# A change to a kernel

A Trainium2 kernel in raw Bass. Each change is traced through the code before it is run; then its result is given, and at the end why.

## The inputs

From the reference program:

~~~python
D_MODEL = 1024
BATCH = 1
SEQ = 512
DEPTH = 2
FOX_HEADS = 8
FOX_HEAD_DIM = 64
DIFF_HEADS = 4
DIFF_HEAD_DIM = 64
DIFF_V_DIM = 2 * DIFF_HEAD_DIM
FOX_WIDTH = FOX_HEADS * FOX_HEAD_DIM
DIFF_WIDTH = DIFF_HEADS * DIFF_V_DIM
MIX_WIDTH = FOX_WIDTH + DIFF_WIDTH
D_FF = 2816
Q_BLOCK = 128
ROPE_THETA = 10000.0
NORM_EPS = 1e-5
FFN_RES_WEIGHT = 0.5
IN_SPLITS = [FOX_WIDTH, FOX_WIDTH, FOX_WIDTH, FOX_HEADS,
             2 * DIFF_HEADS * DIFF_HEAD_DIM, 2 * DIFF_HEADS * DIFF_HEAD_DIM, DIFF_WIDTH]
IN_COLS = int(sum(IN_SPLITS))
IN_OFFSETS = [int(v) for v in np.cumsum(IN_SPLITS)[:-1]]
CHUNK = 64
RMS_EPS = 1e-6
M_HEADS = 4
M_HEAD_DIM = D_MODEL // 4
M_WIDTH = M_HEADS * M_HEAD_DIM
CONV_K = 4
P_GROUPS = 4
P_WINDOWS = (2, 4, 8, 16)
P_GROUP_DIM = D_MODEL // 4
P_WIDTH = P_GROUPS * P_GROUP_DIM
A_IN = 3 * M_WIDTH + 2 * M_HEADS + 2 * P_WIDTH
A_OUT_IN = M_WIDTH + P_WIDTH
C_HEADS = 8
QK_NOPE = 128
QK_ROPE = 64
QK_HEAD = QK_NOPE + QK_ROPE
V_HEAD = 128
def setup_inputs(seed=0):
    out = dict(first_inputs(seed))
    for name, value in second_inputs(seed + 1).items():
        if name != "x":
            out[name + "_2"] = value
    return out
def setup_inputs(seed=0):
    import zlib
    import numpy as np
    out = dict(_drawn_inputs(seed))
    spreads = {}
    factors = {'ffn1_norm': 3.072,
     'lambda_q2': 3.473,
     'diff_subln': 2.718,
     'ffn2_norm': 4.394,
     'a_norm_g_2': 2.756,
     'a_conv_b_2': 2.892,
     'a_head_norm_g_2': 7.653,
     'a_skip_2': 8.0,
     'c_norm_g_2': 8.0,
     'c_q_norm_g_2': 8.0,
     'c_kv_norm_g_2': 8.0,
     'c_qn_g_2': 8.0,
     'c_kn_g_2': 8.0}
    for name, (base, spread) in spreads.items():
        noise = np.random.default_rng([zlib.crc32(name.encode()), seed]).standard_normal(out[name].shape)
        drawn = base * np.exp(spread * noise) if base else spread * noise
        out[name] = __import__('jax').numpy.asarray(drawn.astype(out[name].dtype))
    for name, factor in factors.items():
        out[name] = (out[name] * factor).astype(out[name].dtype)
    return out
~~~

## The kernel

This version passes the check below. Parts that the changes do not touch are left out, as marked.

~~~python
import math
from contextlib import ExitStack
import concourse.bass as bass
from concourse import mybir
P = 128
D = 1024
S = 512
KT = D // P
TB = S // P
DEPTH = 2
D_FF = 2816
FT = D_FF // P
# ... lines 13 to 23 left out
QT, KVT = Q_LORA // P, KV_LORA // P
# ... lines 25 to 52 left out
C_LATENT = [("cq", t) for t in range(QT)] + [("ckv", t) for t in range(KVT)] + [("kpe", 0)]
# ... lines 54 to 57 left out
FINAL = 3 * DEPTH
NORMS = FINAL + 2
# ... lines 60 to 73 left out
TAB = {"identity": 0, "ones": P, "causal_t": 2 * P, "select": 3 * P, "pool_head": (3 + M_HEADS) * P}
# ... lines 75 to 83 left out
def build(nc, x_in, stream, cols_in, tab_in, rope_in, pos_in, out):
    with ExitStack() as ctx:
        def sem(name):
            return ctx.enter_context(nc.semaphore(name))
# ... lines 88 to 114 left out
        sqsum = place("sqsum", [P, S])
        tmp = place("tmp", [P, 4, S])
        tmp_r = place("tmp_r", [P, 4, S], F32R, at=here[0] - 4 * 4 * S)
# ... lines 118 to 151 left out
        d_raw = place("d_raw", [P, DIFF_HEADS, S], at=O_AT + 4 * S * (KT + 4))
        cos_sin = place("cos_sin", [P, 2, S], at=O_AT + 2 * 4 * S * KT)
        gate_rows = place("gate_rows", [8, 3, S], at=O_AT + 4 * S * KT)
        negcum = place("negcum", [8, S])
        cum_part = place("cum_part", [8, S], BF16, at=O_AT)
        ones_r = place("ones_r", [P, P], F32R, at=arena_bytes - 5 * P)
        v_feat = sqsum
        bank = [ctx.enter_context(nc.psum_tensor(f"bank{b}", [P, S], F32)) for b in range(3)]
        score = ctx.enter_context(nc.psum_tensor("score", [P, 2, S], F32))
        flip_bank = ctx.enter_context(nc.psum_tensor("flip_bank", [P, 2, S], F32))
        bank += [score[:, 0, :], score[:, 1, :], flip_bank[:, 0, :], flip_bank[:, 1, :]]
        bank.append(ctx.enter_context(nc.psum_tensor("bank7", [P, S], F32)))
        identity = tab[:, 0:P]
        ones = tab[:, P:2 * P]
        def table(name, n=P):
            return tab[:, TAB[name]:TAB[name] + n]
        def table_b(name, n=P, h=0, rows=slice(0, P)):
            return tabb[rows, TABB[name] + n * h:TABB[name] + n * h + n]
        def col(name, i=0, rows=slice(0, P)):
            return cols[rows, COLS[name] + i:COLS[name] + i + 1]
        cols_in_sem, tables_in = sem("cols_in_sem"), sem("tables_in")
        tables_b_in = sem("tables_b_in")
        identity_in = sem("identity_in")
        x_in_sem = [sem(f"x_in{i}") for i in range(X_PARTS)]
        landed = [sem(f"landed{b}") for b in range(SLOTS)]
        hi_ready = sem("hi_ready")
        lo_ready = sem("lo_ready")
# ... lines 179 to 185 stand in the diff
        sd_ready = sem("sd_ready")
        final_sq_ready, final_ss, final_sum, factor_root, factor_inverse, factor_spread = (
            sem(n) for n in ("final_sq_ready", "final_ss", "final_sum", "factor_root", "factor_inverse", "factor_spread"))
        small_ready = sem("small_ready")
        lam_prod, lam_sum, lam_exp = sem("lam_prod"), sem("lam_sum"), sem("lam_exp")
        x_turned = sem("x_turned")
        up_evac = sem("up_evac")
        gate_silu = sem("gate_silu")
        prod_ready, hid_half, hid_ready = sem("prod_ready"), sem("hid_half"), sem("hid_ready")
        down_done = sem("down_done")
        in_evac = sem("in_evac")
        rope_in_sem = sem("rope_in_sem")
        rot_in = [sem("rot_in_q"), sem("rot_in_k")]
        rope_mul, rope_sum = sem("rope_mul"), sem("rope_sum")
        qk_half, qk_ready = sem("qk_half"), sem("qk_ready")
        v_turned, v_half, v_ready = (sem(n) for n in ("v_turned", "v_half", "v_ready"))
        g_step = sem("g_step")
        cum_ready = sem("cum_ready")
        scored, maxed, exped = sem("scored"), sem("maxed"), sem("exped")
        weighed, flipped, flip_half, flip_out = (sem(n) for n in ("weighed", "flipped", "flip_half", "flip_out"))
        mixed = sem("mixed")
        d_squared, d_split, d_ss, d_var_in, d_root, d_norm = (
            sem(n) for n in ("d_squared", "d_split", "d_ss", "d_var_in", "d_root", "d_norm"))
        od_half, od_ready, of_half, of_ready = (sem(n) for n in ("od_half", "od_ready", "of_half", "of_ready"))
        block = ctx.enter_context(nc.Block())
        half_gain = {0: "ffn1_norm0", 1: "mix_norm0", 2: "ffn2_norm0", 3: "ffn1_norm1", 4: "mix_norm1",
                     5: "ffn2_norm1", FINAL + 1: "c_norm"}
# ... lines 213 to 257 left out
        def norm_index(r):
            return r - 1 - (r > FINAL)
# ... lines 260 to 269 left out
            nc.scalar.wait_ge(landed[s], count(16 * (n // SLOTS + 1), it, 16))
            if n >= SLOTS:
                nc.scalar.wait_ge(unit_used, count(n - SLOTS + 1, it, SLOTS))
            nc.scalar.activation(w_hi[:, s, :], w_raw[:, s, :], ACT.Copy).then_inc(hi_ready, 1)
        def act_h_tile(r, m):
            nc.scalar.wait_ge(x_ready, x_count(r) + m + 1)
            if r != FINAL:
                if m >= 2:
                    nc.scalar.wait_ge(sq_added, KT * norm_index(r) + m - 1)
                nc.scalar.activation(tmp[:, m % 2, :], x[:, m, :], ACT.Square).then_inc(sq_ready, 1)
            nc.scalar.activation(h_hi[:, m, :], x[:, m, :], ACT.Copy, scale=gain(r, m)).then_inc(h_half, 1)
            if r == FINAL:
                nc.scalar.activation(final_sq[:, m, :], x[:, m, :], ACT.Square).then_inc(final_sq_ready, 1)
        def act_root(r):
            nc.scalar.wait_ge(ss_ready, norm_index(r) + 1)
            eps = small[:, 0:1] if r <= FINAL else small[:, 1:2]
            nc.scalar.activation(tmp[:, 2, :], bank[7][:, :], ACT.Sqrt, scale=1.0 / D, bias=eps).then_inc(sd_ready, 1)
        def pool_squares(r):
            for m in range(KT):
                nc.gpsimd.wait_ge(sq_ready, 8 * norm_index(r) + m + 1)
                if m == 0:
                    if r > 1:
                        nc.gpsimd.wait_ge(ss_ready, norm_index(r))
                    if r in (2, 5):
                        nc.gpsimd.wait_ge(cum_ready, r // 3 + 1)
                    nc.gpsimd.tensor_copy(sqsum[:, :], tmp[:, 0, :]).then_inc(sq_added, 1)
                else:
# ... lines 297 to 302 stand in the diff
            s = n % SLOTS
            nc.vector.wait_ge(hi_ready, count(n + 1, it, SLOTS))
            nc.vector.tensor_tensor(w_lo[:, s, :], w_raw[:, s, :], w_hi[:, s, :].bitcast(F32),
                                    ALU.subtract).then_inc(lo_ready, 1)
        def dve_cut_narrow(n, width):
            s = n % SLOTS
            raw = w_raw[:, s, :].rearrange("p (k c) -> p k c", k=KT)
            high = w_hi[:, s, :].rearrange("p (k c) -> p k c", k=KT)
            nc.vector.wait_ge(hi_ready, n + 1)
            nc.vector.tensor_tensor(high[:, :, 32:32 + width], raw[:, :, 0:width], high[:, :, 0:width].bitcast(F32),
                                    ALU.subtract).then_inc(lo_ready, 1)
        def dve_h_tile(r, m):
            nc.vector.wait_ge(h_half, KT * r + m + 1)
            nc.vector.scalar_tensor_tensor(out=h_lo[:, m, :], in0=x[:, m, :], scalar=gain(r, m),
                                           in1=h_hi[:, m, :].bitcast(F32), op0=ALU.mult,
                                           op1=ALU.subtract).then_inc(h_ready, 1)
        def dve_norm(r):
            nc.vector.wait_ge(sd_ready, norm_index(r) + 1)
            nc.vector.reciprocal(rstd[:, :], tmp[:, 2, :])
            nc.vector.drain()
        def pe_three(dst, whi, wlo, xhi, xlo, start, stop):
            nc.tensor.matmul(dst, whi, xhi, start=start, stop=False)
            nc.tensor.matmul(dst, whi, xlo, start=False, stop=False)
            return nc.tensor.matmul(dst, wlo, xhi, start=False, stop=stop)
        def pe_two(dst, w, xhi, xlo, start, stop):
            nc.tensor.matmul(dst, w, xhi, start=start, stop=False)
            return nc.tensor.matmul(dst, w, xlo, start=False, stop=stop)
        def pe_unit(n, it, dst, hi, lo, arrive=None):
            s = n % SLOTS
            nc.tensor.wait_ge(lo_ready, count(n + 1, it, SLOTS))
            for kt in range(8):
                if arrive:
                    arrive(kt)
                ins = pe_three(dst, w_hi[:, s, P * kt:P * kt + P], w_lo[:, s, P * kt:P * kt + P],
                            hi[:, kt, :], lo[:, kt, :], kt == 0, kt == 7)
            ins.then_inc(unit_used, 1)
# ... lines 339 to 346 stand in the diff
        @block.sync
        def _(sp):
            sp.dma_start(tab[:, 0:P], tab_in[:, 0:P]).then_inc(identity_in, 16)
            sp.dma_start(w_raw[:, 0, :], stream[0, :, :]).then_inc(landed[0], 16)
            x_rows = x_in.rearrange("(b p) d -> p b d", p=P)
            for i in range(X_PARTS):
                part = slice(D // X_PARTS * i, D // X_PARTS * (i + 1))
                sp.dma_start(x_tok[:, :, part], x_rows[:, :, part]).then_inc(x_in_sem[i], 16)
            sp.dma_start(w_raw[:, 1, :], stream[1, :, :]).then_inc(landed[1], 16)
            sp.dma_start(tab[:, P:NTAB], tab_in[:, P:NTAB]).then_inc(tables_in, 16)
            for n in range(2, SLOTS):
                sp.dma_start(w_raw[:, n, :], stream[n, :, :]).then_inc(landed[n], 16)
            sp.dma_start(tab_in_f32[:, :], tab_in[:, NTAB:]).then_inc(tables_b_in, 16)
            def loads(n0, first, rounds):
                with sp.Fori(first, rounds) as it:
                    for c in range(SLOTS):
                        s = (n0 + c) % SLOTS
                        sp.wait_ge(unit_used, it * SLOTS + (n0 + c - SLOTS + 1))
                        sp.dma_start(w_raw[:, s, :], stream[bass.ds(it * SLOTS + (n0 + c), 1), :, :]
                                     .rearrange("o p n -> p (o n)")).then_inc(landed[s], 16)
            def ffn(n0):
                loads(n0, 0 if n0 else 1, FFN_UNITS // SLOTS)
                for n in range(n0 + FFN_UNITS // SLOTS * SLOTS, n0 + FFN_UNITS):
                    load(sp, n, n)
            def rotate(layer, i):
                kind, g = MIX_ORDER[i]
                if kind not in ("q", "k") or not is_diff(g):
# ... lines 374 to 376 left out
                for q in range(4):
                    sp.dma_start(tmp[32 * q:32 * q + 32, 2 + j, :],
                                 tmp[32 * (q ^ 1):32 * (q ^ 1) + 32, j, :]).then_inc(rot_in[j], 16)
# ... lines 380 to 393 left out
        def _(pool):
            def rope_products(layer, kind, g):
# ... lines 396 to 398 left out
                nc.gpsimd.tensor_tensor(tmp[:, 2 + j, :], tmp[:, 2 + j, :], cos_sin[:, 1, :], ALU.mult)
                nc.gpsimd.tensor_tensor(tmp[:, j, :], tmp[:, j, :], cos_sin[:, 0, :],
                                        ALU.mult).then_inc(rope_mul, 1)
            def low_half(layer, kind, g):
                hi, lo = (q_hi, q_lo) if kind == "q" else (k_hi, k_lo)
                pool.wait_ge(qk_half, qk_count(layer, kind, g))
                nc.gpsimd.tensor_tensor(lo[:, g % 2, :], tmp[:, int(kind == "k"), :], hi[:, g % 2, :].bitcast(F32),
                                        ALU.subtract).then_inc(qk_ready, 1)
# ... lines 407 to 422 left out
        def _(act):
            def ffn(f, r, n0):
                def up(c, it):
                    if c >= 2 or it is not None or (r > 1 and c):
                        act_cut(n0 + c + 2, it)
                    j = 22 * f + c // 2 + 1
                    if c % 2 == 0:
                        act.wait_ge(up_evac, count(4 + UP_UNITS * f + c + 1, it, 4))
                        nc.scalar.activation(tmp[:, 1, :], tmp[:, 0, :], ACT.Silu).then_inc(gate_silu, 1)
                    else:
                        act.wait_ge(prod_ready, count(j, it, 2))
                        dst = hid_hi[:, c // 2, :] if it is None else \
                            hid_hi[:, bass.ds(it * 2 + c // 2, 1), :].rearrange("p o n -> p (o n)")
                        nc.scalar.activation(dst, tmp[:, 3, :], ACT.Copy).then_inc(hid_half, 1)
                for c in range(4):
                    up(c, None)
                with act.Fori(1, FT // 2) as it:
                    for c in range(4):
                        up(c, it)
# ... lines 442 to 454 left out
            def mixer(layer, r, n0):
# ... lines 456 to 467 left out
                def high_half(kind, g):
# ... lines 469 to 474 left out
                    nc.scalar.activation((q_hi if kind == "q" else k_hi)[:, g % 2, :], tmp[:, int(kind == "k"), :],
# ... lines 476 to 620 left out
        def _(dve):
# ... lines 622 to 629 left out
            def ffn(f, r, n0):
                def up(c, it):
                    if c >= 2 or it is not None or (r > 1 and c):
                        dve_cut(n0 + c + 2, it)
                    dve.wait_ge(unit_used, count(n0 + c + 1, it, SLOTS))
                    nc.vector.tensor_tensor(tmp[:, 2 * (c % 2), :], bank[c][:, :], rstd[:, :],
                                            ALU.mult).then_inc(up_evac, 1)
                    if c % 2:
                        j = 22 * f + c // 2 + 1
                        dve.drain()
                        dve.wait_ge(gate_silu, count(j, it, 2))
                        nc.vector.tensor_tensor(tmp[:, 3, :], tmp[:, 1, :], tmp[:, 2, :],
                                                ALU.mult).then_inc(prod_ready, 1)
                        dve.wait_ge(hid_half, count(j, it, 2))
                        if it is None:
                            hi, lo = hid_hi[:, c // 2, :], hid_lo[:, c // 2, :]
                        else:
                            tile = bass.ds(it * 2 + c // 2, 1)
                            hi = hid_hi[:, tile, :].rearrange("p o n -> p (o n)")
                            lo = hid_lo[:, tile, :].rearrange("p o n -> p (o n)")
                        nc.vector.tensor_tensor(lo, tmp[:, 3, :], hi.bitcast(F32), ALU.subtract).then_inc(hid_ready, 1)
                for c in range(4):
                    up(c, None)
                with dve.Fori(1, FT // 2) as it:
                    for c in range(4):
                        up(c, it)
# ... lines 656 to 668 left out
            def mixer(layer, r, n0):
                def evacuate(i):
# ... lines 671 to 682 left out
                    elif kind == "v":
# ... lines 684 to 686 left out
                    else:
# ... lines 688 to 690 left out
                        nc.vector.scalar_tensor_tensor(
                            out=tmp[:, j, :], in0=in_bank(kind)[:, :], scalar=1.0 if j else HEAD ** -0.5, in1=rstd[:, :],
                            op0=ALU.mult, op1=ALU.mult).then_inc(in_evac, 1)
                def gates_min():
                    dve.wait_ge(g_step, 3 * layer + 3)
                    nc.vector.scalar_tensor_tensor(out=gate_rows[:, 0, :], in0=gate_rows[:, 0, :], scalar=0.0,
                                                   in1=gate_rows[:, 1, :], op0=ALU.min, op1=ALU.subtract)
                def gates_sum():
                    dve.drain()
                    nc.vector.tensor_tensor_scan(negcum[:, :], gate_rows[:, 2, :], gate_rows[:, 0, :], 0.0, ALU.mult,
                                                 ALU.subtract)
                def gates_part(i):
                    dve.drain()
                    ins = nc.vector.tensor_copy(cum_parts[CUM_ROWS[i]:CUM_ROWS[i] + 8, :], negcum[:, :])
                    if i < 2:
                        nc.vector.tensor_copy(cum_part[:, :], negcum[:, :])
                        dve.drain()
                        nc.vector.tensor_tensor(negcum[:, :], negcum[:, :], cum_part[:, :], ALU.subtract)
                    else:
                        ins.then_inc(cum_ready, 1)
                def rope_add(kind, g):
                    j = int(kind == "k")
                    dve.wait_ge(rope_mul, 2 * DIFF_HEADS * layer + 2 * g + j + 1)
                    nc.vector.tensor_tensor(tmp[:, j, :], tmp[:, j, :], tmp[:, 2 + j, :], ALU.add).then_inc(rope_sum, 1)
                def v_low(g):
                    dve.wait_ge(v_half, DIFF_HEADS * layer + g + 1)
                    src = in_bank("v")[:, :].rearrange("p (b n) -> p b n", b=TB)
                    nc.vector.tensor_tensor(v_lo[:, g % 2, :, :], src, v_hi[:, g % 2, :, :].bitcast(F32),
                                            ALU.subtract).then_inc(v_ready, 1)
# ... lines 720 to 723 left out
                def weigh(k):
# ... lines 725 to 730 left out
                    if is_diff(g):
# ... lines 732 to 734 left out
                        nc.vector.scalar_tensor_tensor(out=p0, in0=p0, scalar=softstat[:, 2 * k, 2:3], in1=p1,
                                                       op0=ALU.mult, op1=ALU.subtract).then_inc(weighed, 1)
# ... lines 737 to 739 left out
                def flip_low(k):
                    g, b = STEPS[k]
                    dve.wait_ge(flip_half, TB * DIFF_HEADS * layer + k + 1)
                    nc.vector.tensor_tensor(pt_lo[:, 0, 0:b + 1, P * b:P * b + P],
                                            flip_bank[:, b % 2, 0:P * (b + 1)].rearrange("p (b n) -> p b n", n=P),
                                            pt_hi[:, 0, 0:b + 1, P * b:P * b + P].bitcast(F32),
                                            ALU.subtract).then_inc(flip_out, 1)
                def pair_low(p):
                    dve.wait_ge(of_half, GROUPS // 2 * layer + p + 1)
                    nc.vector.tensor_tensor(o_lo[:, p, :], bank[7][:, :], o_hi[:, p, :].bitcast(F32),
                                            ALU.subtract).then_inc(of_ready, 1)
                def diff_low(h):
                    dve.wait_ge(od_half, DIFF_HEADS * layer + h + 1)
                    nc.vector.tensor_tensor(o_lo[:, 4 + h, :], d_raw[:, h, :], o_hi[:, 4 + h, :].bitcast(F32),
                                            ALU.subtract).then_inc(od_ready, 1)
# ... lines 755 to 767 left out
                for k in range(NSTEP + 1):
# ... lines 769 to 804 left out
                    if b == 2 and 1 <= g <= DIFF_HEADS:
                        dve.wait_ge(d_squared, DIFF_HEADS * layer + g)
                        nc.vector.tensor_tensor(d_sq_lo[:, (g - 1) % 2, :], d_sq[:, (g - 1) % 2, :],
                                                d_sq_hi[:, g - 1, :].bitcast(F32), ALU.subtract).then_inc(d_split, 1)
# ... lines 809 to 842 left out
            nc.vector.memset(ones_r[:, :].bitcast(F32), 1.0)
# ... lines 844 to 846 left out
            for layer in range(DEPTH):
                for i in range(2):
                    ins = nc.vector.tensor_tensor(tmp[0:HEAD, 3, 2 * layer + i:2 * layer + i + 1],
# ... lines 850 to 858 left out
            for m in range(KT):
                dve.wait_ge(h_half, m + 1)
                nc.vector.scalar_tensor_tensor(out=h_lo[:, m, :], in0=x_bank(m)[:, :], scalar=gain(0, m),
                                               in1=h_hi[:, m, :].bitcast(F32), op0=ALU.mult,
                                               op1=ALU.subtract).then_inc(h_ready, 1)
                if m in (1, 3):
                    x_copy(m // 2)
            dve_cut(1)
            for m in range(2, KT):
                x_copy(m)
            dve_cut(2)
            dve.wait_ge(factor_root, 1)
            nc.vector.reciprocal(d_stat[:, 0:TB], d_stat[:, 0:TB]).then_inc(factor_inverse, 1)
            dve_cut(3)
            dve.wait_ge(tables_b_in, 16)
            nc.vector.tensor_copy(tabb[:, :], tab_in_f32[:, :])
            dve.wait_ge(factor_spread, 1)
            nc.vector.tensor_copy(rstd[:, :], bank[7][:, :])
            dve.wait_ge(lam_exp, 1)
            for layer in range(DEPTH):
                nc.vector.scalar_tensor_tensor(out=lam[:, 4 + layer:5 + layer], in0=lam[:, 2 * layer:2 * layer + 1],
                                               scalar=lambda_init(layer), in1=lam[:, 2 * layer + 1:2 * layer + 2],
                                               op0=ALU.add, op1=ALU.subtract)
                nc.vector.tensor_scalar(lam[:, 6 + layer:7 + layer], col(f"subln{layer}"),
                                        1.0 - lambda_init(layer), None, ALU.mult)
            dve.drain()
            for layer in range(DEPTH):
                n0, r = layer * LAYER_UNITS, 3 * layer
                ffn(2 * layer, r + 1, n0)
                mixer(layer, r + 2, n0 + FFN_UNITS)
                ffn(2 * layer + 1, r + 3, n0 + FFN_UNITS + MIX_UNITS)
        @block.tensor
        def _(pe):
            def ffn(f, r, n0):
# ... lines 893 to 905 stand in the diff
                with pe.Fori(1, FT // 2) as it:
                    for c in range(4):
                        up(c, it)
                n0 += UP_UNITS
                def down(j, it, order, tile):
                    s = (n0 + j) % SLOTS
                    pe.wait_ge(lo_ready, count(n0 + j + 1, it, SLOTS))
                    pe.wait_ge(hid_ready, count(FT * f + j + 1, it, 4))
                    for m in order:
                        if j == 0 and m < 4:
                            pe.wait_ge(up_evac, UP_UNITS * (f + 1) + m + 1)
                        ins = pe_three(bank[m][:, :], w_hi[:, s, P * m:P * m + P], w_lo[:, s, P * m:P * m + P],
                                    hid_hi[:, tile, :], hid_lo[:, tile, :], j == 0 and it is None, False)
                    ins.then_inc(unit_used, 1)
                for j in range(4):
                    down(j, None, (4, 5, 6, 7, 0, 1, 2, 3), j)
                with pe.Fori(0, 3) as it:
                    for c in range(4):
                        s = (n0 + c) % SLOTS
                        pe.wait_ge(lo_ready, count(n0 + 4 + c + 1, it, SLOTS))
                        pe.wait_ge(hid_ready, count(FT * f + 4 + c + 1, it, 4))
                        tile = bass.ds(it * 4 + (4 + c), 1)
                        xhi = hid_hi[:, tile, :].rearrange("p o n -> p (o n)")
                        xlo = hid_lo[:, tile, :].rearrange("p o n -> p (o n)")
                        for m in range(8):
                            ins = pe_three(bank[m][:, :], w_hi[:, s, P * m:P * m + P], w_lo[:, s, P * m:P * m + P],
                                        xhi, xlo, False, False)
                        ins.then_inc(unit_used, 1)
# ... lines 934 to 948 left out
            def mixer(layer, r, n0):
# ... lines 950 to 977 left out
                def out_early(part):
                    for m, kt in OUT_EARLY[OUT_CUT[part]:OUT_CUT[part + 1]]:
                        if kt == 4:
# ... lines 981 to 983 left out
                            elif m == 2:
# ... lines 985 to 1037 left out
                    pe.wait_ge(flip_out, NSTEP * layer + TB * (g + 1))
                    pe.wait_ge(v_ready, GROUPS * layer + g + 1)
                    if 1 <= g <= DIFF_HEADS:
                        pe.wait_ge(d_var_in, DIFF_HEADS * layer + g)
                    if g > DIFF_HEADS:
                        pe.wait_ge(of_ready, GROUPS // 2 * layer + g - DIFF_HEADS)
                    if g == 0:
                        pe.wait_ge(in_evac, MIX_IN * layer + in_unit("gates", 0) + 1)
                    if is_diff(g):
                        for kb in range(TB):
                            ins = pe_three(bank[7][:, P * kb:S], v_hi[:, g % 2, kb, :], v_lo[:, g % 2, kb, :],
                                           pt_hi[:, 0, kb, P * kb:S], pt_lo[:, 0, kb, P * kb:S], kb == 0, kb == TB - 1)
                    else:
                        for kb in range(TB):
                            for c in range(2):
                                rows = slice(HEAD * c, HEAD * c + HEAD)
                                ins = nc.tensor.matmul(bank[7][rows, P * kb:S], v_full[:, g % 2, kb, rows],
                                                       pt[:, c, kb, P * kb:S],
                                                       start=kb == 0, stop=kb == TB - 1)
                    ins.then_inc(mixed, 1)
                def diff_sums(h):
                    pe.wait_ge(d_squared, DIFF_HEADS * layer + h + 1)
                    nc.tensor.matmul(bank[7][:, :], ones_r[:, :], d_sq_hi[:, h, :], start=True, stop=False)
                    pe.wait_ge(d_split, DIFF_HEADS * layer + h + 1)
                    nc.tensor.matmul(bank[7][:, :], ones_r[:, :], d_sq_lo[:, h % 2, :], start=False,
                                     stop=True).then_inc(d_ss, 1)
                for i in range(AHEAD):
# ... lines 1065 to 1073 stand in the diff
                    g, b = k // TB, k % TB
                    scores(k)
                    if k < PACED:
                        for step in range(DENSE[k], DENSE[k + 1]):
                            in_step(step // KT, step % KT)
                    else:
                        out_early(k - PACED)
                    if k:
                        flip(k - 1)
                    if b == 1 and g:
                        mix(g - 1)
                    if b == 3 and 1 <= g <= DIFF_HEADS:
                        diff_sums(g - 1)
                    for _, h in units_at(k, "v"):
                        turn_v(h)
                out_early(4)
                flip(NSTEP - 1)
                out_early(5)
                mix(GROUPS - 1)
                out_early(6)
                for m in range(3):
                    out_step(m, 3, False, True)
                for kt in (5, 6, 7, 0, 1, 2, 3):
                    out_step(3, kt, False, kt == 3)
                for m in range(4, KT):
                    pe.wait_ge(lo_ready, n0 + MIX_IN + m + 1)
                    for kt in (4, 5, 6, 7, 0, 1, 2, 3):
# ... lines 1101 to 1114 left out
            def lam_sums():
# ... lines 1116 to 1118 left out
                nc.tensor.matmul(bank[6][:, 0:4], ones[0:HEAD, :], tmp[0:HEAD, 3, 0:4], start=True,
# ... lines 1120 to 1198 left out
        def w_sum(h):
            return tmp[:, 2, 0:3 * P] if h < M_HEADS - 1 else pooled[:, 0, 0:3 * P]
# ... lines 1201 to 1206 left out
        for kind, _ in A_ORDER:
# ... lines 1208 to 1220 left out
        def _(pool):
# ... lines 1222 to 1237 left out
            for t in range(KT):
                pool.wait_ge(xm_half, t + 1)
                nc.gpsimd.tensor_tensor(xm_lo[:, t % 2, :], tmp[:, t % 2, :], xm_hi[:, t % 2, :].bitcast(F32),
                                        ALU.subtract).then_inc(xm_ready, 1)
# ... lines 1242 to 1249 left out
        def _(act):
# ... lines 1251 to 1264 left out
            def conv_out(t):
# ... lines 1266 to 1268 left out
                nc.scalar.activation(xm_hi[:, t % 2, :], tmp[:, t % 2, :], ACT.Copy).then_inc(xm_half, 1)
# ... lines 1270 to 1305 left out
            for i, (kind, t) in enumerate(A_ORDER):
# ... lines 1307 to 1348 left out
                if g is not None:
# ... lines 1350 to 1352 left out
                    for j in range(2):
                        nc.scalar.activation(pm_hi[:, j, :], tmp[:, 2 + j, :], ACT.Copy).then_inc(pm_half, 1)
# ... lines 1355 to 1372 left out
        def _(dve):
# ... lines 1374 to 1387 left out
            def gates_sums(part):
# ... lines 1389 to 1391 left out
                if part == 0:
# ... lines 1393 to 1395 left out
                    nc.vector.tensor_tensor(z, z, e, ALU.subtract)
                    dve.drain()
                    nc.vector.tensor_tensor_scan(e, one, z, 0.0, ALU.mult, ALU.add)
                else:
# ... lines 1400 to 1402 left out
                    nc.vector.scalar_tensor_tensor(out=i, in0=i, scalar=col("b_if", 0, slice(0, 4)), in1=f, op0=ALU.add,
                                                   op1=ALU.subtract)
# ... lines 1405 to 1407 left out
                    nc.vector.scalar_tensor_tensor(out=f, in0=big, scalar=-1.0, in1=f, op0=ALU.mult,
                                                   op1=ALU.subtract).then_inc(m_rows_ready, 1)
            def conv(t):
                xm, acc = tmp[:, t % 2, :], xc[:, t // 2 % 3, t % 2, :]
# ... lines 1412 to 1420 left out
            def conv_low(t):
                dve.wait_ge(xc_half, t + 1)
                nc.vector.tensor_tensor(xc_lo[:, t % 2, :], xc[:, t // 2 % 3, t % 2, :], xc_hi[:, t % 2, :].bitcast(F32),
                                        ALU.subtract).then_inc(xc_ready, 1)
# ... lines 1425 to 1483 left out
            def head_low(h):
                for j in range(2):
                    dve.wait_ge(ya_half, 2 * h + j + 1)
                    nc.vector.tensor_tensor(ya[:, 2 * h + j, 1, :], hm[:, j, :], ya[:, 2 * h + j, 0, :].bitcast(F32),
                                            ALU.subtract).then_inc(ya_ready, 1)
# ... lines 1489 to 1493 left out
            def gate_low(t):
                dve.wait_ge(yb_half, t + 1)
                nc.vector.tensor_tensor(yb[:, t, 1, :], gate_p[:, t % 2, :], yb[:, t, 0, :].bitcast(F32),
                                        ALU.subtract).then_inc(yb_ready, 1)
            def window_means(i):
# ... lines 1499 to 1502 left out
                xp = tmp[:, t % 2, :]
# ... lines 1504 to 1514 left out
                nc.vector.scalar_tensor_tensor(out=tmp[:, 2 + t % 2, 16:S], in0=src[:, 16:S], scalar=1.0 / w,
                                               in1=xp[:, 16:S], op0=ALU.mult, op1=ALU.subtract)
                nc.vector.tensor_tensor(src[:, 0:16], src[:, 0:16], tab[:, at:at + 16], ALU.mult)
                dve.drain()
                ins = nc.vector.tensor_tensor(tmp[:, 2 + t % 2, 0:16], src[:, 0:16], xp[:, 0:16], ALU.subtract)
                if t % 2:
                    ins.then_inc(pmix_ready, 1)
            for i, (kind, t) in enumerate(A_ORDER):
# ... lines 1523 to 1559 left out
                if kind == "xm":
                    if t >= 2:
                        dve.wait_ge(xm_ready, t - 1)
                    nc.vector.tensor_tensor(tmp[:, t % 2, :], a_bank(i)[:, :], rstd[:, :], ALU.mult).then_inc(a_evac, 1)
# ... lines 1564 to 1579 left out
                if i == 3:
                    dve.wait_ge(factor_spread, 3)
                    nc.vector.tensor_copy(sqsum[:, :], bank[4][:, :])
                if i in (4, 5):
                    gates_sums(i - 4)
                if 14 <= i < 14 + KT:
                    m = i - 14
                    nc.vector.scalar_tensor_tensor(out=x[:, m, :], in0=x[:, m, :], scalar=col("final_norm", m),
                                                   in1=sqsum[:, :], op0=ALU.mult, op1=ALU.mult).then_inc(x_ready, 1)
                g = mix_after(i)
                if g is not None:
                    for j in range(2):
                        dve.wait_ge(pm_half, 2 * g + j + 1)
                        nc.vector.tensor_tensor(pm_lo[:, j, :], tmp[:, 2 + j, :], pm_hi[:, j, :].bitcast(F32),
                                                ALU.subtract).then_inc(pm_ready, 1)
# ... lines 1595 to 1599 left out
            ang, turns = tmp[:, 2, :], tmp[:, 1, :]
# ... lines 1601 to 1638 left out
        def _(pe):
# ... lines 1640 to 1670 left out
            def m_mix(h, b):
# ... lines 1672 to 1676 left out
                elif b == 0:
# ... lines 1678 to 1683 left out
                if b == 0:
                    ins = nc.tensor.matmul(bank[6][:, 0:1], w[:, 0:P], ones[:, 0:1], start=True, stop=True)
                if b == TB - 1:
                    pe.wait_ge(w_added, 2 * (h + 1))
                    for c in range(1, TB):
                        nc.tensor.matmul(bank[6][:, c:c + 1], w_sum(h)[:, P * (c - 1):P * c], ones[:, 0:1], start=c == 1,
                                         stop=False)
                    ins = nc.tensor.matmul(bank[6][:, b:b + 1], w[:, 0:P], ones[:, 0:1], start=False, stop=True)
                ins.then_inc(m_used, 1)
            def head_squares(h):
                pe.wait_ge(hsq_added, h + 1)
                for b in range(TB):
                    ins = nc.tensor.matmul(bank[6][:, TB + b:TB + b + 1], hsq[:, 0, P * b:P * b + P], ones[:, 0:1],
# ... lines 1697 to 1708 left out
            def unit(i):
# ... lines 1710 to 1727 left out
                elif kind == "v":
# ... lines 1729 to 1737 left out
                elif kind == "pool":
# ... lines 1739 to 1826 left out
        C_OUTS = [("ckv", 0), ("ckv", 1), ("kpe", 0), ("lat", 0), ("cq", 0), ("kvspread", 0), ("cq", 1), ("cq", 2),
# ... lines 1828 to 1862 left out
        ckv = place("ckv", [P, KVT, S], at=row_at(40))
# ... lines 1864 to 1871 left out
        k_sq_lo = tmp_r[:, 2:4, :]
        kpe, turned, k_sq = sqsum[:, :], tmp[:, 1, :], tmp[:, 2:4, :]
        co_raw = tmp[:, 0, :].rearrange("p (j n) -> p j n", j=2)
# ... lines 1875 to 1896 left out
        C_FREED = {"ckv": ckv_in, "kpe": kpe_in, "lat": lat_in, "cq": lat_ready, "kvspread": ckv_norm, "k": k_evac,
                   "v": v_evac, "rope": r_evac, "q": q_evac, "z": z_evac, "xt": x_ready, "qsum": q_sums_in,
                   "ksum": k_rooted}
        def freed(kind, t):
            return {"kvspread": KVT, "xt": KT * (NORMS + 1) + t + 1}.get(kind, t + 1)
# ... lines 1902 to 1907 left out
        def _(pool):
# ... lines 1909 to 1913 left out
            def key_squares(u):
                for j in range(2):
# ... lines 1916 to 1920 left out
                    nc.gpsimd.tensor_tensor(k_sq_lo[:, j, :], k_sq[:, j, :], k_sq_hi[k_at(u)][:, j, :].bitcast(F32),
                                            ALU.subtract).then_inc(k_split, 1)
# ... lines 1923 to 1936 left out
        def _(act):
            def latent(kind, t):
                act.wait_ge(unit_used, C_START + c_unit(kind, t) + 1)
                src = c_bank(kind, t)[:, :]
                if kind == "ckv":
                    nc.scalar.activation(ckv_sq[:, t, :], src, ACT.Square)
                    nc.scalar.activation(ckv[:, t, :], src, ACT.Copy, scale=col("kv_norm", t)).then_inc(ckv_in, 1)
# ... lines 1944 to 2027 left out
            for i, (kind, t) in enumerate(C_ORDER[:C_HEADS_AT]):
                act_cut(C_START + i + 2)
                if i == 0:
                    act_root(NORMS - 1)
# ... lines 2032 to 2034 left out
                if i == 4:
                    act.wait_ge(ckv_norm, KVT)
                    for j in range(KVT):
                        nc.scalar.activation(ckv_hi[:, j, :], ckv[:, j, :], ACT.Copy).then_inc(ckv_half, 1)
                if kind in ("ckv", "cq"):
                    latent(kind, t)
                if kind == "kpe":
                    act.wait_ge(kpe_in, 1)
                    nc.scalar.activation(kpe_sq, tmp[:, 0, :], ACT.Square)
# ... lines 2044 to 2118 left out
        def _(dve):
# ... lines 2120 to 2127 left out
            def cq_low(t):
                dve.wait_ge(cq_squared, t + 1)
                nc.vector.scalar_tensor_tensor(out=cq_lo[:, t, :], in0=c_bank("cq", t)[:, :], scalar=col("q_norm", t),
                                               in1=cq_hi[:, t, :].bitcast(F32), op0=ALU.mult,
                                               op1=ALU.subtract).then_inc(lat_ready, 1)
# ... lines 2133 to 2196 left out
            def out_low(u, half):
# ... lines 2198 to 2200 left out
                nc.vector.tensor_tensor(lo, co_raw, co_hi[:, 2 * u:2 * u + 2, cut].bitcast(F32),
                                        ALU.subtract).then_inc(co_ready, 1)
            def extra_cut(j):
                dve.wait_ge(hi_ready, C_OUT + SLOTS + j + 1)
                nc.vector.tensor_tensor(wx_lo[:, j, :], wx_raw[:, j, :], wx_hi[:, j, :].bitcast(F32),
                                        ALU.subtract).then_inc(lo_ready, 1)
            for i, (kind, t) in enumerate(C_ORDER[:C_HEADS_AT]):
                dve_cut(C_START + i + 2)
                if i == 1:
                    dve_norm(NORMS - 1)
                if i == 2:
                    dve.wait_ge(unit_used, C_START + i + 1)
                    nc.vector.tensor_tensor(tmp[:, 0, :], c_bank("kpe", 0)[:, :], rstd[:, :], ALU.mult).then_inc(kpe_in, 1)
                    kv_variance()
                    dve.drain()
                    nc.vector.tensor_scalar(kpe, tmp[:, 0, :], col("kn_rope"), None, ALU.mult).then_inc(kpe_gained, 1)
                if i == 3:
# ... lines 2218 to 2222 left out
                    for j in range(KVT):
                        nc.vector.tensor_tensor(ckv[:, j, :], ckv[:, j, :], c_bank("kvspread", 0)[:, :],
                                                ALU.mult).then_inc(ckv_norm, 1)
                if i == 4:
                    for j in range(KVT):
                        dve.wait_ge(ckv_half, j + 1)
                        nc.vector.tensor_tensor(ckv_lo[:, j, :], ckv[:, j, :], ckv_hi[:, j, :].bitcast(F32),
                                                ALU.subtract).then_inc(ckv_ready, 1)
# ... lines 2231 to 2283 left out
            for i, (b, g) in enumerate(OUT_ORDER):
                dve.wait_ge(out_summed, i + 1)
                if i == 0:
                    dve.wait_ge(x_ready, KT * (NORMS + 2))
# ... lines 2288 to 2291 left out
        def _(pe):
# ... lines 2293 to 2298 left out
            def dense(kind, t, first, last, beside=None):
                n = C_START + c_unit(kind, t)
                s = n % SLOTS
                dst = fresh(kind, t) if first == 0 else c_bank(kind, t)
                if first == 0:
                    pe.wait_ge(lo_ready, n + 1)
                for kt in range(first, last):
                    if (kind, t) == C_ORDER[0]:
                        pe.wait_ge(h_ready, KT * (NORMS - 1) + kt + 1)
                    ins = pe_three(dst[:, :], w_hi[:, s, P * kt:P * kt + P], w_lo[:, s, P * kt:P * kt + P],
                                   h_hi[:, kt, :], h_lo[:, kt, :], kt == 0, kt == KT - 1)
                    if kt == KT - 1:
                        ins.then_inc(unit_used, 1)
                    if beside:
                        beside(kt)
# ... lines 2314 to 2353 left out
            def column(dst, at, b, *tiles):
                for i, tile in enumerate(tiles):
                    ins = nc.tensor.matmul(dst[:, at:at + 1], tile[:, P * b:P * b + P], ones[:, 0:1], start=i == 0,
# ... lines 2357 to 2362 left out
            def kv_sums(step):
                dst, b = (fresh if step == 0 else c_bank)("lat", 0), step % TB
                if step < TB:
                    column(dst, b, b, sqsum)
# ... lines 2367 to 2386 left out
            def key_sum(u, j):
                dst = fresh("ksum", 2 * u + j)
                pe.wait_ge(k_split, 2 * u + j + 1)
                nc.tensor.matmul(dst[:, :], ones_r[:, :], k_sq_hi[k_at(u)][:, j, :], start=True, stop=False)
                nc.tensor.matmul(dst[:, :], ones_r[:, :], k_sq_lo[:, j, :], start=False, stop=True).then_inc(k_summed, 1)
# ... lines 2392 to 2432 left out
                                               c_pt[:, k % 2, j, P * kb:P * kb + P], start=kb == 0, stop=kb == b)
                ins.then_inc(c_mixed, 1)
            def out_part(b, g, kts):
                i = OUT_BANK.index((b, g))
                hi, lo = (wx_hi, wx_lo) if g else (w_hi, w_lo)
                dst = c_out_bank(b, g)[:, :].rearrange("p (m n) -> p m n", n=P)
                at = slice(P * b, P * b + P)
                for kt in kts:
                    if kt == 0:
                        pe.wait_ge(lo_ready, C_OUT + SLOTS * (g + 1))
                        if i < 3:
                            fresh("out", i)
                        elif i < 5:
                            pe.wait_ge(c_exped, CSTEP)
                        elif i < 7:
                            pe.wait_ge(c_flip_out, CSTEP)
                        else:
                            pe.wait_ge(co_prod, 2 * PAIRS)
                    pe.wait_ge(co_ready, 2 * (kt // 2) + b // 2 + 1)
                    ins = pe_three(dst, co_hi[:, kt, at], co_lo(kt)[:, at], hi[:, :, P * kt:P * kt + P],
                                   lo[:, :, P * kt:P * kt + P], kt == 0, kt == C_HEADS - 1)
                    if kt == C_HEADS - 1:
                        ins.then_inc(out_summed, 1)
            def turn(m):
                dst = fresh("xt", m)
                for b in range(TB):
                    ins = nc.tensor.transpose(dst[:, P * b:P * b + P], x[:, m, P * b:P * b + P], identity)
                ins.then_inc(x_turned, 1)
# ... lines 2461 to 2470 stand in the diff
                    pe.wait_ge(c_inverse, 1)
                    spread(fresh("kvspread", 0), kv_inv).then_inc(c_spread, 1)
                if kind == "kv":
                    keys_values(t)
                    latent_sums()
                if (kind, t) == ("z", 0):
                    dense("z", 0, 0, KT - 1)
                    key_sum(0, 0)
                    dense("z", 0, KT - 1, KT)
                    key_sum(0, 1)
                if kind in ("r", "q"):
                    queries(kind, t)
                if (kind, t) == ("z", 1):
                    dense("z", 1, 0, 4)
                    query_sums(0, 0)
                    dense("z", 1, 4, 5)
                    query_sums(0, 1)
                    dense("z", 1, 5, KT)
            for k, (u, b) in enumerate(C_STEPS):
                scores(k)
                for kind, t in C_UNITS_AT[k]:
                    if kind in ("q", "r"):
                        queries(kind, t)
                    if kind == "kv":
                        keys_values(t)
                    if kind == "z" and b == 2:
                        query_sums(u + 1, 0)
                        dense(kind, t, 0, 1)
                        query_sums(u + 1, 1)
                        dense(kind, t, 1, 4)
                        key_sum(u + 1, 0)
                        key_sum(u + 1, 1)
                        dense(kind, t, 4, KT)
                    elif kind == "z":
                        dense(kind, t, 0, KT)
# ... lines 2506 to 2535 left out
def _second(np, a, add):
# ... lines 2537 to 2541 left out
    for kind, t in A_EVENTS:
        if kind == "gates":
            add(_by_column(np, gates, 0))
        elif kind == "qk":
            add(*(_by_column(np, a[f"a_w_{k}_2"][0, t], 0, M_DIM, M_DIM) for k in "qk"))
        elif kind == "v":
            add(_by_column(np, a["a_w_v_2"][0, t], 0, M_DIM, M_DIM))
        elif kind == "pool":
# ... lines 2550 to 2556 left out
    cuts = {"cq": 0, "ckv": Q_LORA, "z": Q_LORA + KV_LORA + QK_ROPE}
    pe = w[:, Q_LORA + KV_LORA:Q_LORA + KV_LORA + QK_ROPE]
    for kind, t in C_EVENTS:
# ... lines 2560 to 2562 left out
        elif kind == "q":
            add(*(_by_column(np, uq, QK_HEAD * h) for h in two))
        elif kind == "r":
            add(*(np.concatenate([_by_column(np, uq, QK_HEAD * h + QK_NOPE, QK_ROPE, QK_ROPE) for h in (2 * j, 2 * j + 1)],
                                 axis=2) for j in two))
        elif kind == "kv":
# ... lines 2569 to 2574 left out
def _stream(np, a):
# ... lines 2576 to 2581 left out
    def ffn(up, down):
        for j in range(FT):
            add(_by_column(np, up, P * j))
            add(_by_column(np, up, D_FF + P * j))
# ... lines 2586 to 2680 left out
~~~

## The check

Each version is built for the chip and then run in the instruction-level simulator with its race detector on. The run must end, and the outputs must be finite and agree with the reference within bounds. A version can fail by a data race, a semaphore race, a deadlock, NaN or inf, wrong values, a read of memory that it has not written, or a refusal by the build. The simulator fills memory that was never written with NaN and refuses most reads of bytes that still belong to an earlier tile. The race detector takes semaphore waits and drains, with what follows from them, as order. Queue order serves between TensorE's matmuls and transposes, except in the row-tile case below; on another engine it does not order a compute instruction's write after an earlier compute instruction's read, whatever the distance. It also counts as data races, when nothing orders them, two engines on one PSUM bank and 32-partition quadrant, reads included; two matmuls from different row tiles of one tiling mode into one bank and quadrant; and two Pool instructions in which different Q7 cores both read or both write the same 16 partitions, the cores being counted from each operand's start partition. A wait on an engine's compute instruction covers its earlier compute instructions. Most reads of SBUF or PSUM bytes last written under another tensor's name are refused, padding included.

## Change 1, to the kernel above

~~~diff
--- before.py
+++ after.py
@@ -179,7 +179,7 @@
         unit_used = sem("unit_used")
         x_ready = sem("x_ready")
         sq_ready = sem("sq_ready")
-        sq_added = sem("sq_added")
+        sq_added, ss_in = sem("sq_added"), sem("ss_in")
         h_half = sem("h_half")
         h_ready = sem("h_ready")
         ss_ready = sem("ss_ready")
@@ -297,6 +297,10 @@
                     nc.gpsimd.wait_ge(sq_added, 8 * norm_index(r) + m)
                     nc.gpsimd.tensor_tensor(sqsum[:, :], sqsum[:, :], tmp[:, m % 2, :],
                                             ALU.add).then_inc(sq_added, 1)
+            nc.gpsimd.drain()
+            nc.gpsimd.tensor_copy(tmp_r[:, 3, :], sqsum[:, :])
+            nc.gpsimd.drain()
+            nc.gpsimd.tensor_tensor(tmp_r[:, 2, :], sqsum[:, :], tmp[:, 3, :], ALU.subtract).then_inc(ss_in, 1)
         def dve_cut(n, it=None):
             if n >= UNITS:
                 return
@@ -339,8 +343,9 @@
         def pe_h_arrive(r):
             return lambda kt: nc.tensor.wait_ge(h_ready, KT * r + kt + 1)
         def pe_sum_squares(r):
-            nc.tensor.wait_ge(sq_added, KT * norm_index(r) + KT)
-            nc.tensor.matmul(bank[7][:, :], ones, sqsum[:, :], start=True, stop=True).then_inc(ss_ready, 1)
+            nc.tensor.wait_ge(ss_in, norm_index(r) + 1)
+            nc.tensor.matmul(bank[7][:, :], ones_r[:, :], tmp_r[:, 3, :], start=True, stop=False)
+            nc.tensor.matmul(bank[7][:, :], ones_r[:, :], tmp_r[:, 2, :], start=False, stop=True).then_inc(ss_ready, 1)
         def load(sp, n, source):
             sp.wait_ge(unit_used, n - SLOTS + 1)
             sp.dma_start(w_raw[:, n % SLOTS, :], stream[source, :, :]).then_inc(landed[n % SLOTS], 16)
@@ -893,13 +898,14 @@
                 def up(c, it, arrive=None):
                     pe.wait_ge(up_evac, count(UP_UNITS * f + c + 1, it, 4))
                     pe_unit(n0 + c, it, bank[c][:, :], h_hi, h_lo, arrive)
+                def squares_beside(kt):
+                    if kt == KT // 2:
+                        pe_sum_squares(r - 1)
                 up(0, None, first_arrive if r == 1 else pe_h_arrive(r - 1))
-                if r > 1:
-                    pe_sum_squares(r - 1)
                 for c in range(1, 4):
                     if r == 1 and c == 2:
                         pe.wait_ge(x_ready, KT)
-                    up(c, None)
+                    up(c, None, squares_beside if r > 1 and c == 1 else None)
                     if r == 1 and c == 1:
                         lam_sums()
                         first_factors()
@@ -1065,9 +1071,9 @@
                     for kt in range(KT):
                         if i == 0:
                             pe.wait_ge(h_ready, KT * (r - 1) + kt + 1)
+                        if i == 1 and kt == KT // 2:
+                            pe_sum_squares(r - 1)
                         in_step(i, kt)
-                    if i == 0:
-                        pe_sum_squares(r - 1)
                     if i == 4:
                         turn_v(0)
                 for k in range(NSTEP):
@@ -2461,10 +2467,12 @@
             for i, (kind, t) in enumerate(C_ORDER[:C_HEADS_AT]):
                 if i < 3:
                     pe.wait_ge(x_ready, x_count(NORMS - 1) + A_OUT_BANK.index(i) + 1)
-                if kind in ("ckv", "cq"):
+                if i == 1:
+                    dense(kind, t, 0, KT // 2)
+                    pe_sum_squares(NORMS - 1)
+                    dense(kind, t, KT // 2, KT)
+                elif kind in ("ckv", "cq"):
                     dense(kind, t, 0, KT)
-                if i == 0:
-                    pe_sum_squares(NORMS - 1)
                 if kind == "kpe":
                     dense(kind, t, 0, KT, kv_sums)
                 if (kind, t) == ("cq", 0):
~~~

### Trace

1. Hunks in order.
 - Lines 179–185: adds the semaphore `ss_in` beside `sq_added`.
 - Lines 297 on, end of `pool_squares`: Pool drain, copy of `sqsum` to `tmp_r[:, 3, :]`, drain, then a subtract of `tmp[:, 3, :]` from `sqsum` into `tmp_r[:, 2, :]`, which increments `ss_in`.
 - Lines 339 on, `pe_sum_squares`: waits on `ss_in`; two F32R matmuls with `ones_r` over `tmp_r` slots 3 and 2 replace one F32 matmul, in bank 7.
 - Lines 893 on, PE `ffn`: the sum moves from after unit 0 to inside unit 1, before kt 4, for r > 1.
 - Lines 1065 on, PE `mixer`: the sum moves from after input unit 0 to inside unit 1, before kt 4.
 - Lines 2461 on, third part: unit 0 dense is plain, unit 1 is split at kt 4 around the sum.

2. Semaphore counts. `ss_in` rises by 1 per call of `pool_squares(r)`, and PE waits for `norm_index(r) + 1`. With DEPTH 2, FINAL is 6 and NORMS is 8. For r = 1 the wait is 1, for r = 3 it is 3, for r = 5 it is 5, and for r = 7 `norm_index` gives 7 - 1 - 1 = 5, so the wait is 6. The old wait, `KT * norm_index(r) + KT`, ran 8, 24, 40, 48, which is the same sequence in units of eight. `act_h_tile` skips the squares for r == FINAL, so no seventh increment is needed. Only one engine increments `ss_in`. The counts close.

3. Old readers and writers of slots 2 and 3. In `ffn`, DVE writes `tmp[:, 3, :]` with `prod_ready`, ACT reads it into `hid_hi`, and DVE reads it into `hid_lo` with `hid_ready`. Can Pool overwrite slot 3 while one of them still reads? The down units wait `hid_ready` up to the last tile; the new x is made from their banks, ACT waits `x_ready` before `Square`, and Pool waits `sq_ready` for m = 7 before the new copy. `hid_ready` follows `hid_half` and the DVE read itself. Slot 2 was read by the product that preceded `prod_ready`. For the FFN the chain closes. The mixer tail that uses slots 2 and 3 is partly left out; its rope users precede the scores, mixes and output units, and hence `x_ready`.

4. New readers against later writers. `act_root` writes `tmp[:, 2, :]` after `ss_ready`, which the second matmul, the reader of slot 2, increments. The first matmul read slot 3 earlier on the same queue, and a wait on an instruction covers the earlier ones. DVE writes slots 0 and 2 of the next FFN only with `rstd`, after `sd_ready`. The next `pool_squares` waits `ss_ready` at m = 0. Does any later writer of `sqsum`, for instance through `v_feat`, meet Pool's new reads of `sqsum`? Evacuations need `rstd`, which needs `ss_ready`, which needs `ss_in`. This closes too.

5. `ones_r`. It is memset by DVE through `ones_r[:, :].bitcast(F32)`, the same tensor, before the layer loop. Its place at `arena_bytes - 5 * P` serves `diff_sums` in both layers and `key_sum` in the last part, so it stays live. The first new read is for r = 1, far after the memset, with DVE `h_ready` and `x_ready` increments between. Ones are exact in F32R.

6. Values. High part rounded to F32R plus the F32R residue is the same split that `diff_sums` uses with `d_sq_hi` and `d_sq_lo`. Both terms go to bank 7, first `start=True`, second `start=False, stop=True`. By the Trainium skill's page on PSUM, the first clears the bits of bank 7 only, and the group interrupted at kt 4 is in another bank, so its partial sum survives. Legal operands: Pool touches SBUF only, and PE's moving operand is 512 wide.

7. Move inside unit 1: can it deadlock in the FFN? PE now needs `lo_ready` for unit n0 + 1 before the sum. DVE's `up(0)` needs `rstd`, hence the sum. The cuts in `up` begin at n0 + c + 2 with c = 1, that is unit n0 + 3, so units n0 to n0 + 2 are cut before the loop body, in lines left out. In the third part DVE cuts C_START + 2 and C_START + 3 before `dve_norm` at i = 1, and ACT cuts C_START + 2 before `act_root`; unit C_START + 1 is cut earlier. The matching mixer lines are left out, and nothing printed shows a cycle there.

8. Bank 7 at the new place: the x tile whose sum lay in bank 7 was read from it before `x_ready`, and unit 0 waits `h_ready` for kt = 7, so PE's later write to bank 7 follows. In the third part `dense(kind, t, KT // 2, KT)` uses `c_bank` and repeats neither `fresh` nor the `lo_ready` wait; `kt == KT - 1` still increments `unit_used` once. This closes.

9. Pool order of the three added instructions. The first drain covers the last add into `sqsum`. The second covers the write of slot 3 before it is read. Timing is ordered.

10. Names in the same three instructions. The write is `nc.gpsimd.tensor_copy(tmp_r[:, 3, :], sqsum[:, :])`. The read is `tmp[:, 3, :]` in `nc.gpsimd.tensor_tensor(tmp_r[:, 2, :], sqsum[:, :], tmp[:, 3, :], ALU.subtract)`. Are these the same bytes? `tmp = place("tmp", [P, 4, S])` takes 4 * 512 * 4 = 8192 bytes, and `tmp_r` is placed at `here[0] - 4 * 4 * S`, which is 8192 bytes back, the start of `tmp`. Slot 3 is bytes 6144 to 8191 of both. So the bytes were last written under the name `tmp_r` and are read under the name `tmp`, by a different tensor and not a bitcast view. The check refuses such a read.

11. Could existing code make this crossing legal? `key_squares` reads `k_sq` (from `tmp`) and writes `k_sq_lo` (from `tmp_r`); `key_sum` reads `k_sq_lo`, the name that wrote. Every high-part read elsewhere goes through `.bitcast(F32)` on the same tensor, as `d_sq_hi[:, g - 1, :].bitcast(F32)`. No printed read crosses the two names after a write by the other. No DVE or ACT write under `tmp` can come between, because only a drain stands there. The suspicion does not close.

12. Other crossings: PE reads `tmp_r` slots 3 and 2, both written under `tmp_r`. `act_root` then writes slot 2 under `tmp` in full, and `dve_norm` reads it under `tmp`. In the FFN, slot 3 is written in full under `tmp` by the product before reading. Only the one Pool operand is at fault.

13. Weighing. Counts, order, banks and the moved sum hold where printed. The Pool subtract of the first norm, r = 1, reads `tmp[:, 3, :]` straight after `tmp_r[:, 3, :]` was written, on every schedule and before any matmul of the changed sum. The forecast is a refused read of bytes that belong to another tensor, at the first `pool_squares`. A cycle in the left-out mixer lines would be met only later.

Verdict before the run: it reads memory that it has not written, or goes out of bounds (chance of passing: 6 in 100).

### Result

The version read memory that it had not written, or went out of bounds.

~~~text
RuntimeError: Attempt to read data for sbuf tensor tmp_64 (id: 22) accessed memory that's potentially conflicting with
  - tmp_r_65 (line 97, 
~~~

## Trying a fix

Step 10 already found it. The message's refused reader `tmp_64` (id 22) is `tmp`, and the conflicting `tmp_r_65` is `tmp_r`. The message's line 97 goes with `tmp_r_65`, and the text is cut there. The repair has to read slot 3 through `tmp_r`, as F32.

~~~diff
--- before.py
+++ after.py
@@ -301,5 +301,6 @@
             nc.gpsimd.tensor_copy(tmp_r[:, 3, :], sqsum[:, :])
             nc.gpsimd.drain()
-            nc.gpsimd.tensor_tensor(tmp_r[:, 2, :], sqsum[:, :], tmp[:, 3, :], ALU.subtract).then_inc(ss_in, 1)
+            nc.gpsimd.tensor_tensor(tmp_r[:, 2, :], sqsum[:, :], tmp_r[:, 3, :].bitcast(F32),
+                                    ALU.subtract).then_inc(ss_in, 1)
         def dve_cut(n, it=None):
             if n >= UNITS:
~~~

The subtract now reads slot 3 under the name that wrote it, with the second drain between. Bytes, counts and space are unchanged, and no other printed read crosses the names. What remains is what the refusal may have hidden: a left-out user of slots 2 or 3 near the last norm, such as `ang`, or a cycle around the moved sum in the mixer. The printed chains through `x_ready`, `sq_ready` and `ss_ready` make both unlikely. Chance of passing: 82 in 100.

The patched version passed the check.

The run confirms the patch, and with it that the simulator finds no cycle and no race in the moved sum or in slots 2 and 3; the patched version was not run on a chip. The patch only quiets the check: the subtract takes the same bytes in the same order as before. It gives up nothing of the change and adds no order. No printed line shows another place to mend.

## Why change 1 failed

The deciding rule comes from the check: most reads of bytes last written under another tensor's name are refused. The patch differs from the failing version only in the `in1` operand of the Pool subtract, so that read was the refused one. Before the change `pool_squares` wrote nothing through `tmp_r`, and the sum read `sqsum` itself.

By the code, only the checker objects. Both names reach the same bytes, the drain orders write before read, and both instructions start at the same partition, so each Q7 core reads what it wrote itself. The chip was not run.

The trace in hindsight. The forecast of the trace was right. Step 10 decided it, and its 8192 bytes and slot 3 at 6144 to 8191 recount correctly, though they rest on `place`, which is left out.

Step 11 has a false sentence: "Every high-part read elsewhere goes through `.bitcast(F32)`". PE reads high parts without it, as `d_sq_hi[:, h, :]` in `diff_sums` and `k_sq_hi[k_at(u)][:, j, :]` in `key_sum`. The printed subtractions of an F32R high part elsewhere do use it, while `gates_part` subtracts its BF16 part `cum_part[:, :]` without a bitcast. The same step's reason that no DVE or ACT write comes between, "because only a drain stands there", does not hold either: a Pool drain does not hold another engine. Where the lines are printed, the chain of step 4 does, since those writes wait for the sum and so for `ss_in`.

Steps 3 and 7, for the mixer, and step 11, for who rewrites `k_sq`, lean on left-out lines. The pass of the patched version settles, for the simulator, the doubts about counts, bank 7, `ones_r` and the moved sum.

To carry over. When a change writes bytes that two tensors share, check that each read of those bytes uses the name that last wrote them, with a bitcast where the dtype must differ.
